# A change to a kernel

A Trainium2 kernel in raw Bass. Each change is traced through the code before it is run; then its result is given, and at the end why.

## The inputs

From the reference program:

~~~python
D_MODEL = 1024
BATCH = 1
SEQ = 512
DEPTH = 1
CHUNK = 64
Q_BLOCK = 128
D_CONV = D_MODEL // 2
CONV_WIDTH = 31
N_DIFF_HEADS = 4
DIFF_HEAD_DIM = 64
VALUE_HEAD_DIM = 2 * DIFF_HEAD_DIM
D_ATTN = N_DIFF_HEADS * VALUE_HEAD_DIM
D_IN = 2 * D_CONV + 3 * D_ATTN
REL_BUCKETS = 32
REL_MAX_DIST = 128
N_EXPERTS = 32
TOP_K = 4
D_FF = D_MODEL
SWIGLU_LIMIT = 7.0
SWIGLU_ALPHA = 1.702
MOE_BLOCK = 128
EPS = 1e-5
kernel_name = "hybrid_conv_diffattn_moe_block"
_drawn_inputs = setup_inputs
def setup_inputs(seed: int = 0) -> dict:
    key = jax.random.key(seed)
    ks = jax.random.split(key, 21)
    f32 = jnp.float32
    def nrm(k, shape, scale):
        return jax.random.normal(k, shape, f32) * scale
    return {
        "x": nrm(ks[0], (BATCH, SEQ, D_MODEL), 1.0),
        "norm_mix_g": 1.0 + nrm(ks[1], (DEPTH, D_MODEL), 0.02),
        "w_in": nrm(ks[2], (DEPTH, D_MODEL, D_IN), D_MODEL ** -0.5),
        "conv_w": nrm(ks[3], (DEPTH, CONV_WIDTH, D_CONV), CONV_WIDTH ** -0.5),
        "conv_b": nrm(ks[4], (DEPTH, D_CONV), 0.01),
        "conv_ln_g": 1.0 + nrm(ks[5], (DEPTH, D_CONV), 0.02),
        "conv_ln_b": nrm(ks[6], (DEPTH, D_CONV), 0.01),
        "q_norm_g": 1.0 + nrm(ks[7], (DEPTH, 2, DIFF_HEAD_DIM), 0.02),
        "k_norm_g": 1.0 + nrm(ks[8], (DEPTH, 2, DIFF_HEAD_DIM), 0.02),
        "lambda_qk": nrm(ks[9], (DEPTH, 4, DIFF_HEAD_DIM), 0.1),
        "subln_g": 1.0 + nrm(ks[10], (DEPTH, VALUE_HEAD_DIM), 0.02),
        "rel_bias": nrm(ks[11], (REL_BUCKETS, N_DIFF_HEADS), 0.5),
        "w_out": nrm(ks[12], (DEPTH, D_CONV + D_ATTN, D_MODEL), (D_CONV + D_ATTN) ** -0.5),
        "norm_ffn_g": 1.0 + nrm(ks[13], (DEPTH, D_MODEL), 0.02),
        "router_w": nrm(ks[14], (DEPTH, D_MODEL, N_EXPERTS), D_MODEL ** -0.5),
        "router_b": nrm(ks[15], (DEPTH, N_EXPERTS), 0.01),
        "w_gate_up": nrm(ks[16], (DEPTH, N_EXPERTS, D_MODEL, 2 * D_FF), D_MODEL ** -0.5),
        "b_gate_up": nrm(ks[17], (DEPTH, N_EXPERTS, 2 * D_FF), 0.01),
        "w_down": nrm(ks[18], (DEPTH, N_EXPERTS, D_FF, D_MODEL), D_FF ** -0.5),
        "b_down": nrm(ks[19], (DEPTH, N_EXPERTS, D_MODEL), 0.01),
    }
def setup_inputs(seed=0):
    import zlib
    import numpy as np
    out = dict(_drawn_inputs(seed))
    spreads = {}
    factors = {'conv_b': 3.393, 'conv_ln_b': 3.882, 'router_b': 3.047, 'b_gate_up': 8.0, 'b_down': 8.0}
    for name, (base, spread) in spreads.items():
        noise = np.random.default_rng([zlib.crc32(name.encode()), seed]).standard_normal(out[name].shape)
        drawn = base * np.exp(spread * noise) if base else spread * noise
        out[name] = __import__('jax').numpy.asarray(drawn.astype(out[name].dtype))
    for name, factor in factors.items():
        out[name] = (out[name] * factor).astype(out[name].dtype)
    return out
~~~

## The kernel

This version passes the check below. Parts that the changes do not touch are left out, as marked.

~~~python
import math
from contextlib import ExitStack
import concourse.bass as bass
from concourse import mybir
F32 = mybir.dt.float32
F32R = mybir.dt.float32r
I32 = mybir.dt.int32
U32 = mybir.dt.uint32
ALU = mybir.AluOpType
ACT = mybir.ActivationFunctionType
AX = mybir.AxisListType
P = 128
S, D = 512, 1024
T, KT = S // P, D // P
DC = 512
TAPS = 31
H, DH, DV = 4, 64, 128
BUCKETS, CHUNK = 32, 64
E, TOPK, FF = 32, 4, 1024
# ... lines 20 to 25 left out
STATIC = 3
HALF_SLOTS = 64
HALVES_N = 15
FULLS_N = E - STATIC - HALVES_N
OVER = 20
FULL_COLS = E + OVER + 4
HALF_COLS = HALVES_N + OVER + 5
FULL_AT, HALF_AT = STATIC + HALVES_N - 1, STATIC - 1
NOWHERE = 1 << 20
REL = S + P
CW = 2048
RING, FRONT_RING, HI = 12, 6, 3
N_FRONT = 14
AHEAD = 3
PER_ITEM = 12
UP, DOWN = 8, 4
PE_TAPS, FIRST_TAPS = 24, 16
def bucket_onehot():
    import numpy as np
    half = BUCKETS // 2
# ... lines 46 to 58 left out
def build(nc, x, norm_mix_g, w_in, conv_w, conv_b, conv_ln_g, conv_ln_b, q_norm_g, k_norm_g,
# ... lines 60 to 62 left out
    with ctx:
        base = (nc.sbuf_base + 63) // 64 * 64
        def at(name, shape, dt, offset):
            return nc.alloc_sbuf_tensor_at(name, shape, dt, offset=base + offset)
        def sem(name):
            return ctx.enter_context(nc.semaphore(name))
# ... lines 69 to 71 left out
        c0 = (RING + HI) * CW * 4
# ... lines 73 to 79 left out
        ones_r = at("ones_r", [P, P], F32R, c0 + 1536)
        expert_of = at("expert_of", [P, P], F32, c0 + 2560)
        sel_up = at("sel_up", [P, P], F32R, c0 + 3072)
# ... lines 83 to 89 stand in the diff
        gmix, cb = vecs[:, 0:8], vecs[:, 8:12]
# ... lines 91 to 95 left out
        stat = at("stat", [P, 48], F32, c0 + 6176)
        ss1, rstd1 = stat[:, 0:4], stat[:, 4:8]
        ss2, rstd2 = stat[:, 8:12], stat[:, 12:16]
# ... lines 99 to 114 stand in the diff
        xs = at("xs", [P, T, D], F32, up + 16384)
# ... lines 116 to 138 left out
        prob = at("prob", [P, 2, 2, S], F32, r0 + 74240)
# ... lines 140 to 146 stand in the diff
        qk_rstd = at("qk_rstd", [P, 2, 32], F32, c0 + 3328)
        att = at("att", [P, 2, 8], F32, c0 + 3584)
        inv_sum = at("inv_sum", [P, T * H], F32, c0 + 3648)
# ... lines 150 to 152 left out
        k0 = r0 + 78336
        lg = at("lg", [P, T, E], F32, k0)
        onehj = at("onehj", [P, T, TOPK, E], F32, r0 + 36864)
        lgT = at("lgT", [P, P], F32, r0 + 65536)
# ... lines 157 to 177 stand in the diff
        xT_hi = at("xT_hi", [P, KT, P], F32R, r0 + 20480)
# ... lines 179 to 195 left out
        psum = ctx.enter_context(nc.psum_tensor("psum", [P, 8 * 512], F32))
        def bank(i, n=1):
# ... lines 198 to 204 stand in the diff
        slot_loaded = [sem(f"slot_loaded{s}") for s in range(RING)]
# ... lines 206 to 212 stand in the diff
        tab_ready, brow_done, brow_evac, bias_masked, = (
# ... lines 214 to 224 left out
        scores_done, max_ready, exp_done, pd_ready = (
            sem("scores_done"), sem("max_ready"), sem("exp_done"), sem("pd_ready"))
# ... lines 227 to 229 left out
            sem("oT_done"), sem("oT_hi"), sem("mix_attn"), sem("tile_done"), sem("h1_conv"))
# ... lines 231 to 249 stand in the diff
        xgT_done, xgT_hi, xgT_ready = sem("xgT_done"), sem("xgT_hi"), sem("xgT_ready")
# ... lines 251 to 253 left out
        aT_done, aT_hi_done, aT_ready, y_ready = (
            sem("aT_done"), sem("aT_hi_done"), sem("aT_ready"), sem("y_ready"))
        gd_ready, gdT_done, bias_dn_done, bias_dn_added, bhl_one = (
            sem("gd_ready"), sem("gdT_done"), sem("bias_dn_done"), sem("bias_dn_added"),
            sem("bhl_one"))
        pool_passed = sem("pool_passed")
# ... lines 260 to 263 left out
        rows_chosen = sem("rows_chosen")
# ... lines 265 to 288 left out
        LOGITS, RANKS, GROUPS = (2, 3, 2, 4), (2, 3, 3, 5), P // E
        units = [(qb, h) for qb in range(T) for h in range(H)]
# ... lines 291 to 302 left out
        def half(p):
            return 2 * p + 1 if isinstance(p, int) else p * 2 + 1
# ... lines 305 to 314 left out
        def _(sp):
# ... lines 316 to 398 left out
            def expert_at(table_i, index):
                return sp.value_load(table_i[0:1, bass.ds(index, 1)], min_val=0, max_val=E - 1)
# ... lines 401 to 422 left out
        def _(pool):
            n = 0
            def const(ins):
                nonlocal n
                n += 1
                ins.then_inc(consts, 1)
                pool.wait_ge(consts, n)
            const(nc.gpsimd.memset(ident[:, :], 0.0))
            const(nc.gpsimd.memset(tri[:, :], 1.0))
            const(nc.gpsimd.affine_select(out=ident[:, :], in_=ident[:, :], compare_op=ALU.not_equal,
                                          fill=1.0, base=0, pattern=[[-1, P]], channel_multiplier=1))
            const(nc.gpsimd.affine_select(out=tri[:, :], in_=tri[:, :], compare_op=ALU.is_gt,
                                          fill=0.0, base=0, pattern=[[1, P]], channel_multiplier=-1))
# ... lines 436 to 448 stand in the diff
            const(nc.gpsimd.memset(key_row[:, 0:STATIC], -float(NOWHERE // 2)))
            for b in range(3):
# ... lines 451 to 465 stand in the diff
                smalls += 1
# ... lines 467 to 477 left out
# ... lines 478 to 491 stand in the diff
            pool.wait_ge(chunk_used, N_FRONT)
            for b in range(3):
                nc.gpsimd.iota(e96[b * E:(b + 1) * E, :], pattern=[[0, P]], base=0, channel_multiplier=1,
                               allow_small_or_imprecise_dtypes=True).then_inc(numbers_ready, 1)
                late += 1
                pool.wait_ge(numbers_ready, late)
            last_token = pool.to_reg(S - 1)
            last_half = pool.to_reg(2 * S - 1)
            def gather(n, index):
                if isinstance(n, int) and n == 1:
                    pool.wait_ge(hn_stored, 16 * T)
                    pool.wait_ge(xg_cleared, 1)
                else:
                    pool.wait_ge(xgT_done, n * 2)
                pool.sem_inc(pool_passed, 1)
                pool.indirect_dma_start(
# ... lines 508 to 537 stand in the diff
            pool.wait_ge(numbers_ready, late + 2)
            for b in range(4):
# ... lines 540 to 545 stand in the diff
                pool.wait_ge(y_scattered, (n + 1) * 16)
                pool.sem_inc(y_free, 1)
            def scatter_full(n, place):
                pool.wait_ge(y_ready, n + 1)
                pool.sem_inc(pool_passed, 1)
                pool.indirect_dma_start(
                    out=out, out_offset=bass.IndirectOffsetOnAxis(ap=slots[:, place, TOKEN], axis=0),
                    in_=y_sb[:, :], in_offset=None, bounds_check=last_token,
                    oob_is_err=False, compute_op=ALU.add).then_inc(y_scattered, 16)
                landed(n)
            def scatter_half(n):
                pool.wait_ge(y_ready, n + 1)
                pool.sem_inc(pool_passed, 1)
                pool.indirect_dma_start(
                    out=out_halves, out_offset=bass.IndirectOffsetOnAxis(ap=slots[:, HALF_OUT, TOKEN], axis=0),
# ... lines 561 to 634 stand in the diff
        def _(act):
# ... lines 636 to 681 left out
            def diagonals(first, last):
                act.wait_ge(cw_ready, 1)
                act.wait_ge(chunk_used, 6 if last <= FIRST_TAPS else 8)
                for w in range(first, last):
                    place = diag[:, w, :] if w < FIRST_TAPS else diag_late[:, w - FIRST_TAPS, :]
# ... lines 687 to 994 left out
        def _(dve):
            steps = 0
            def link(ins):
                nonlocal steps
                steps += 1
                ins.then_inc(dve_step, 1)
                dve.wait_ge(dve_step, steps)
            TT = nc.vector.tensor_tensor
            TS = nc.vector.tensor_scalar
            STT = nc.vector.scalar_tensor_tensor
            COPY = nc.vector.tensor_copy
# ... lines 1006 to 1037 left out
            TS(qg, qg, SCALE, None, ALU.mult).then_inc(qg_scaled, 1)
            TT(rw[:, :, :], rw[:, :, :], gffn_k.unsqueeze(2).to_broadcast([P, KT, E]), ALU.mult).then_inc(rw_scaled, 1)
            def gated(c):
                dve.wait_ge(g_sig, c + 1)
                TT(u_pad[:, c, PAD:], bank(U_BANK[c]), sig_g[:, c, :], ALU.mult).then_inc(conv_in, 1)
            tap = 0
            def conv(count):
                nonlocal tap
# ... lines 1046 to 1052 stand in the diff
                        TS(acc[:, c, :], u_pad[:, c, 0:S], cw_sb[:, c, 0:1], cb[:, c:c + 1], ALU.mult,
                           ALU.add).then_inc(conv_dve, 1)
                    else:
                        dve.wait_ge(conv_dve, dve_taps.index((c, w - 1)) + 1)
                        STT(out=acc[:, c, :], in0=u_pad[:, c, w:w + S], scalar=cw_sb[:, c, w:w + 1],
                            in1=acc[:, c, :], op0=ALU.mult, op1=ALU.add).then_inc(conv_dve, 1)
# ... lines 1059 to 1241 left out
            def choose(t):
# ... lines 1243 to 1252 left out
                link(nc.vector.tensor_reduce(out=mask[:, t, 0, :], in_=ones_of.rearrange("p j e -> p e j"),
                                             axis=AX.X, op=ALU.add))
                COPY(mask_r[:, t, :], mask[:, t, 0, :]).then_inc(mask_ready, 1)
                COPY(mask[:, t, 1:3, :], mask[:, t, 0:1, :].to_broadcast([P, 2, E])).then_inc(mask_copied, 1)
            def position(t):
# ... lines 1258 to 1279 stand in the diff
            def down_bias_low():
                dve.wait_ge(bias_dn_hi, 1)
                low = slice(2 * E, 3 * E)
                TT(b_dhl[low, :], b_dn[low, :], b_dhl[low, :].bitcast(F32), ALU.subtract).then_inc(bias_dn_split, 1)
# ... lines 1284 to 1325 left out
            position(3)
# ... lines 1327 to 1333 stand in the diff
            def order():
# ... lines 1335 to 1341 stand in the diff
                key, rank, first, limit, flag = (f96[0:96, c:c + 1] for c in (0, 1, 2, 3, 4))
                link(TS(key, n, float(E), key_col[0:96], ALU.mult, ALU.add))
                link(STT(out=keys[:, :], in0=bank(4)[0:96, 132:132 + E], scalar=float(E), in1=key_row[0:96, :], op0=ALU.mult,
# ... lines 1345 to 1352 left out
                COPY(table[:, 72:73], flag).then_inc(tables_ready, 1)
                TS(table[:, 0:E], iota_e[0:96, :], rank, first, ALU.is_equal, ALU.mult).then_inc(tables_ready, 1)
# ... lines 1355 to 1381 stand in the diff
                    STT(out=low[:, half * 4:half * 4 + 4, :], in0=bank(6 + half).rearrange("p (k c) -> p k c", k=4),
                        scalar=1.0 / ALPHA, in1=high[:, half * 4:half * 4 + 4, :].bitcast(F32), op0=ALU.mult,
                        op1=ALU.subtract).then_inc(aT_ready, 1)
            def pick(n, numbers, of):
                if not (isinstance(n, int) and n == 0):
                    dve.wait_ge(up_done, n)
                TS(sel_up[:, :], numbers[:, :], of, None, ALU.is_equal).then_inc(sel_up_ready, 1)
# ... lines 1389 to 1415 left out
            def xT_half_out(p):
                dve.wait_ge(xg_halfT_done, p)
                COPY(xT_half[:, :, :], bank(7).rearrange("p (k c) -> p k c", k=4)).then_inc(xT_half_ready, 1)
            def first_steps(b):
                if b == 1:
                    lo_item(b, UP + 0)
                    lo_item(b, UP + 1)
# ... lines 1423 to 1434 stand in the diff
                clip_full(b + 1, b + 1)
# ... lines 1436 to 1441 left out
            def beside_full(p):
# ... lines 1443 to 1454 stand in the diff
                    act_full(2)
                    dve.wait_ge(numbers_ready, 11)
# ... lines 1457 to 1473 left out
            items()
# ... lines 1475 to 1480 stand in the diff
            dve.wait_ge(bias_dn_split, 1)
# ... lines 1482 to 1495 left out
        def _(pe):
            MM = nc.tensor.matmul
# ... lines 1498 to 1742 left out
            def ranks_of_earlier(t):
# ... lines 1744 to 1747 left out
                if t == 3:
                    pe.wait_ge(h1_done, T)
                for s in range(t):
                    pe.wait_ge(mask_ready, s + 1)
                    MM(bank(RANKS[t])[:, 0:E], ones_r[:, :], mask_r[:, s, :], start=(s == 0), stop=False)
            def ranks(t):
                pe.wait_ge(mask_ready, t + 1)
                MM(bank(RANKS[t])[:, 0:E], tri_r[:, :], mask_r[:, t, :], start=(t == 0), stop=True).then_inc(rank_done, 1)
# ... lines 1756 to 1762 stand in the diff
            def first_rows(t, half):
                pe.wait_ge(rows_chosen, t + 1)
                pe.wait_ge(hn_ready, t + 1)
                if t == 0:
                    pe.wait_ge(h1_done, T - 1)
# ... lines 1768 to 1809 left out
            def counts():
# ... lines 1811 to 1815 left out
                for t in range(T):
# ... lines 1817 to 1826 stand in the diff
            def turn_gates():
                pe.wait_ge(gd_ready, 1)
# ... lines 1829 to 1852 left out
            def turn_half(p):
                pe.wait_ge(xg_half_loaded, p * 16)
                for k in range(4):
                    ins = nc.tensor.transpose(bank(7)[:, k * P:(k + 1) * P], xg_half[:, k * P:(k + 1) * P], ident[:, :])
                ins.then_inc(xg_halfT_done, 1)
# ... lines 1858 to 1900 left out
            def use_full(n, number):
                pe.wait_ge(lo_ready, n + 1)
                place = (number - UP + 38) % HI if number < 2 * UP else (number - 2 * UP + 46) % HI
# ... lines 1904 to 1929 left out
            def use_down(body, number, j):
                pe.wait_ge(lo_ready, chunk(body, number) + 1)
                W_hi, W_lo = whi[:, hi_of(number), :], wlo[:, slot(number), :]
                for kk in range(2):
                    k = 2 * j + kk
                    for o in range(2):
                        cols = slice(kk * D + o * 512, kk * D + (o + 1) * 512)
# ... lines 1937 to 1942 stand in the diff
                    if b == 0 and k == 4:
                        pe.wait_ge(xgT_ready, 4)
                    if b == 1 and k == 0:
# ... lines 1946 to 1952 stand in the diff
                if b == 0:
                    transpose_xg(2)
                else:
                    pe.wait_ge(aT_ready, 2 * (b + 1))
                    turn_half(1)
                pe.wait_ge(aT_ready, 2 * (b + 1))
# ... lines 1959 to 1965 stand in the diff
                pe.wait_ge(lin_ready, full(p))
                pe.wait_ge(xgT_ready, p * 2 + 6)
# ... lines 1968 to 1980 stand in the diff
# ... lines 1981 to 1987 left out
# ... lines 1988 to 1993 stand in the diff
# ... lines 1994 to 2042 left out
        args.append(nc.dram_tensor(name, a.shape, mybir.dt.from_np(a.dtype), kind="ExternalInput").ap())
# ... lines 2044 to 2047 left out
~~~

## The check

Each version is built for the chip and then run in the instruction-level simulator with its race detector on. The run must end, and the outputs must be finite and agree with the reference within bounds. A version can fail by a data race, a semaphore race, a deadlock, NaN or inf, wrong values, a read of memory that it has not written, or a refusal by the build. The simulator fills memory that was never written with NaN and refuses most reads of bytes that still belong to an earlier tile.

## Change 1, to the kernel above

~~~diff
--- before.py
+++ after.py
@@ -83,7 +83,6 @@
         rw = at("rw", [P, KT, E], F32, c0 + 4096)
         rb = at("rb", [P, E], F32, c0 + 5120)
         iota_e = at("iota_e", [P, E], F32, c0 + 5248)
-        row_e = at("row_e", [P, E], F32, c0 + 5376)
         cw_sb = at("cw_sb", [P, 4, TAPS], F32, c0 + 5504)
         vecs = at("vecs", [P, 40], F32, c0 + 6016)
         thr = vecs[:, 28:29]
@@ -99,16 +98,17 @@
         so, rstdo = stat[:, 16:32], stat[:, 32:48]
         full_e = at("full_e", [P, FULL_COLS], F32, c0 + 6368)
         full_e_i = at("full_e_i", [1, FULL_COLS], I32, c0 + 6592)
-        full_row_i = at("full_row_i", [1, FULL_COLS], I32, c0 + 6816)
+        full_off = at("full_off", [P, FULL_COLS], F32, c0 + 6816)
         last_pair_i = at("last_pair_i", [1, 1], I32, c0 + 7040)
         half_e = at("half_e", [P, HALF_COLS], F32, c0 + 4608)
         half_e_i = at("half_e_i", [1, HALF_COLS], I32, c0 + 4768)
-        half_row_i = at("half_row_i", [1, HALF_COLS], I32, c0 + 4928)
+        half_off = at("half_off", [P, HALF_COLS], F32, c0 + 4928)
+        place = at("place", [P, P], F32, c0 + 5504)
         expert_half = at("expert_half", [P, P], F32, c0 + 4096)
         key_row = at("key_row", [P, E], F32, c0 + 3840)
         key_col, upper = vecs[:, 38:39], vecs[:, 39:40]
         slots = at("slots", [P, 12, 2], I32, c0 + 7072)
-        FULL_OUT, FULL_IN, HALF_IN, HALF_INDEX, HALF_OUT = 2, 3, 4, 5, 6
+        FULL_OUT, FULL_IN, HALF_IN, HALF_OUT = 2, 3, 4, 5
         r0 = c0 + 7168
         up = FRONT_RING * CW * 4
         bias_raw = at("bias_raw", [P, H, S], F32, up)
@@ -140,7 +140,6 @@
         conv_hi = at("conv_hi", [P, 4, S], F32R, r0 + 66048)
         conv_lo = at("conv_lo", [P, 4, S], F32R, 4 * CW * 4)
         ln_tmp = at("ln_tmp", [P, 4, S], F32, 4 * CW * 4)
-        no_token = at("no_token", [P, P, 2], I32, r0 + 66048)
         cw_raw = at("cw_raw", [TAPS, DC], F32, r0 + 58880)
         lprod = at("lprod", [P, 2, DH], F32, r0 + 57856)
         qk_ss = at("qk_ss", [P, 2, 32], F32, c0 + 3072)
@@ -157,21 +156,21 @@
         fold = at("fold", [P, E], F32, c0 + 3712)
         prod = at("prod", [P, T, TOPK, E], F32, r0 + 38912)
         mask = at("mask", [P, T, 3, E], F32, k0 + 1536)
-        mask_r = at("mask_r", [P, T, E], F32R, c0 + 5504)
+        mask_r = at("mask_r", [P, T, E], F32R, k0 + 1024)
         gates = at("gates", [P, T, 16], F32, k0 + 3200)
-        dest = at("dest", [P, T, TOPK], I32, k0 + 3456)
-        payload = at("payload", [P, T, TOPK, 2], I32, k0 + 3520)
+        chosen_gate = at("chosen_gate", [P, T, TOPK], F32, k0 + 3520)
         idx8 = at("idx8", [P, 8], U32, k0 + 3776)
         top8 = at("top8", [P, T, 8], F32, k0 + 3808)
         f96 = at("f96", [P, 24], F32, k0 + 3936)
         slot0_i = at("slot0_i", [P, 4], I32, k0 + 4096)
         e96 = at("e96", [96, P], F32, r0 + 28672)
+        place_half = at("place_half", [P, P], F32, r0 + 61440)
         table = at("table", [96, 80], F32, r0 + 60416)
         keys = at("keys", [96, E], F32, r0 + 60736)
         smaller = at("smaller", [96, E], F32, r0 + 60864)
-        place_no = at("place_no", [P, AHEAD, P], F32, r0 + 16384)
         pos = at("pos", [P, T, E], F32, k0 + 512)
-        token_no = at("token_no", [P, T], F32, k0 + 1024)
+        told = at("told", [P, 4, T, 2], F32, k0 + 3072)
+        listing = [at("listing_a", [P, 2, T, P], F32, r0 + 74240), at("listing_b", [P, 2, T, P], F32, r0 + 36864)]
         sel_rows = at("sel_rows", [P, T, P], F32, r0 + 17920)
         sel0 = at("sel0", [P, T, AHEAD - 1, P], F32, r0 + 45056)
         xg = at("xg", [P, D], F32, r0 + 16384)
@@ -198,7 +197,6 @@
             return psum[:, i * 512:(i + n) * 512]
         bias_rows = nc.dram_tensor("bias_rows", [H, P * REL], F32).ap()
         hn_rows = nc.dram_tensor("hn_rows", [S, D], F32).ap()
-        slot_table = nc.dram_tensor("slot_table", [E * S + P, 2], I32).ap()
         hn_halves = hn_rows.rearrange("s (a d) -> (s a) d", a=2)
         out_halves = out.rearrange("s (a d) -> (s a) d", a=2)
         x_loaded = [sem(f"x_loaded{t}") for t in range(T)]
@@ -206,7 +204,7 @@
         tab_loaded, gmix_loaded, small_loaded = sem("tab_loaded"), sem("gmix_loaded"), sem("small_loaded")
         g_ffn_loaded, braw_loaded = sem("g_ffn_loaded"), sem("braw_loaded")
         bias_stored, bias_loaded = sem("bias_stored"), sem("bias_loaded")
-        table_filled, hn_stored = sem("table_filled"), sem("hn_stored")
+        hn_stored = sem("hn_stored")
         consts, dve_step, act_step = sem("consts"), sem("dve_step"), sem("act_step")
         xs_done, xT_done, uhi_done, u_ready = (
             sem("xs_done"), sem("xT_done"), sem("uhi_done"), sem("u_ready"))
@@ -231,19 +229,18 @@
         mean_done, centred, squared, var_done, std_done, normed, silu_done, mix_conv = (
             sem("mean_done"), sem("centred"), sem("squared"), sem("var_done"), sem("std_done"),
             sem("normed"), sem("silu_done"), sem("mix_conv"))
-        out_done, h1_done, payload_made = sem("out_done"), sem("h1_done"), sem("payload_made")
+        out_done, h1_done = sem("out_done"), sem("h1_done")
         ss2_done, hn_ready, hnT_done, hnT_evac, logits_done = (
             sem("ss2_done"), sem("hn_ready"), sem("hnT_done"), sem("hnT_evac"), sem("logits_done"))
-        top_ready, gate_exp, mask_ready, rank_done, pay_ready, rows_scattered = (
-            sem("top_ready"), sem("gate_exp"), sem("mask_ready"), sem("rank_done"), sem("pay_ready"),
-            sem("rows_scattered"))
+        top_ready, gate_exp, mask_ready, rank_done = (
+            sem("top_ready"), sem("gate_exp"), sem("mask_ready"), sem("rank_done"))
+        list_chosen, list_done, listed = sem("list_chosen"), sem("list_done"), sem("listed")
         numbers_ready, tables_ready, sort_step, items_ready = (
             sem("numbers_ready"), sem("tables_ready"), sem("sort_step"), sem("items_ready"))
         bhl_hi, bhl_ready, bhl_moved, b_dn_loaded = sem("bhl_hi"), sem("bhl_ready"), sem("bhl_moved"), sem("b_dn_loaded")
         sel0_ready, slot0_done, slot0_ready = sem("sel0_ready"), sem("slot0_done"), sem("slot0_ready")
-        first_slots = sem("first_slots")
-        xg_cleared, full_list, half_list, xg_loaded, list_step, gates_ready, y_scattered, y_free = (
-            sem("xg_cleared"), sem("full_list"), sem("half_list"), sem("xg_loaded"), sem("list_step"),
+        xg_cleared, xg_loaded, list_moved, gates_ready, y_scattered, y_free = (
+            sem("xg_cleared"), sem("xg_loaded"), sem("list_moved"),
             sem("gates_ready"), sem("y_scattered"), sem("y_free"))
         xg_half_loaded, xg_halfT_done, xT_half_ready = sem("xg_half_loaded"), sem("xg_halfT_done"), sem("xT_half_ready")
         sig_half_ready, aT_half_done, aT_half_ready = sem("sig_half_ready"), sem("aT_half_done"), sem("aT_half_ready")
@@ -436,13 +433,9 @@
             const(nc.gpsimd.memset(u_pad[:, :, 0:PAD], 0.0))
             const(nc.gpsimd.memset(inv_dc[:, :], 1.0 / DC))
             const(nc.gpsimd.memset(ones[:, :], 1.0))
-            const(nc.gpsimd.memset(no_token[:, :, 0:1], NOWHERE))
-            const(nc.gpsimd.memset(no_token[:, :, 1:2], 0))
             for b in range(3):
                 const(nc.gpsimd.memset(thr[b * E:(b + 1) * E], float(P * (b + 1))))
             const(nc.gpsimd.iota(iota_e[:, :], pattern=[[1, E]], base=0, channel_multiplier=0,
-                                 allow_small_or_imprecise_dtypes=True))
-            const(nc.gpsimd.iota(row_e[:, :], pattern=[[S, E]], base=0, channel_multiplier=0,
                                  allow_small_or_imprecise_dtypes=True))
             const(nc.gpsimd.iota(key_row[:, :], pattern=[[1, E]], base=0, channel_multiplier=0,
                                  allow_small_or_imprecise_dtypes=True))
@@ -451,15 +444,12 @@
                 const(nc.gpsimd.iota(key_col[b * E:(b + 1) * E, :], pattern=[[0, 1]], base=0, channel_multiplier=1,
                                      allow_small_or_imprecise_dtypes=True))
                 const(nc.gpsimd.memset(key_col[b * E:b * E + STATIC, :], -float(NOWHERE)))
-            const(nc.gpsimd.memset(upper[0:64, :], 0.0))
-            const(nc.gpsimd.memset(upper[64:P, :], 1.0))
+            const(nc.gpsimd.memset(upper[0:64, :], 2.0 * NOWHERE))
+            const(nc.gpsimd.memset(upper[64:P, :], 2.0 * NOWHERE + 1.0))
             for b in range(4):
                 const(nc.gpsimd.iota(expert_of[b * E:(b + 1) * E, :], pattern=[[0, P]], base=0,
                                      channel_multiplier=1, allow_small_or_imprecise_dtypes=True))
             consts_total[0] = n
-            pool.dma_start(slot_table[0:E * S, :].rearrange("(p r) c -> p (r c)", p=P),
-                           no_token[:, :, :].rearrange("p r c -> p (r c)")).then_inc(table_filled, 16)
-            pool.dma_start(slot_table[E * S:E * S + P, :], no_token[:, 0, :]).then_inc(table_filled, 16)
             smalls = 0
             def small(dst, src):
                 nonlocal smalls
@@ -478,14 +468,12 @@
             small(rw[:, :, :], router_w.rearrange("(k p) e -> p k e", p=P))
             small(rb[:, :], router_b.partition_broadcast(P))
             small_total[0] = smalls
-            pool.wait_ge(pd_ready, len(units))
-            nc.gpsimd.iota(payload[:, :, :, 0], pattern=[[P, T], [0, TOPK]], base=0,
-                           channel_multiplier=1).then_inc(payload_made, 1)
             pool.wait_ge(chunk_used, N_FRONT - 2)
-            nc.gpsimd.iota(place_no[:, :, :], pattern=[[S, AHEAD], [1, P]], base=0, channel_multiplier=0,
+            nc.gpsimd.iota(place[:, :], pattern=[[1, P]], base=1, channel_multiplier=0,
                            allow_small_or_imprecise_dtypes=True).then_inc(numbers_ready, 1)
             pool.wait_ge(numbers_ready, 1)
-            nc.gpsimd.iota(token_no[:, :], pattern=[[P, T]], base=-NOWHERE, channel_multiplier=1,
+            pool.wait_ge(pd_ready, len(units))
+            nc.gpsimd.iota(told[:, :, :, 0], pattern=[[0, 4], [P, T]], base=-NOWHERE, channel_multiplier=1,
                            allow_small_or_imprecise_dtypes=True).then_inc(numbers_ready, 1)
             pool.wait_ge(numbers_ready, 2)
             late = 2
@@ -508,30 +496,19 @@
                     out=xg[:, :], out_offset=None, in_=hn_rows,
                     in_offset=bass.IndirectOffsetOnAxis(ap=index, axis=0), bounds_check=last_token,
                     oob_is_err=False).then_inc(xg_loaded, 16)
-            def scatter_rows(t):
-                pool.wait_ge(pay_ready, 1)
-                for j in range(TOPK):
-                    pool.indirect_dma_start(
-                        out=slot_table, out_offset=bass.IndirectOffsetOnAxis(ap=dest[:, t, j:j + 1], axis=0),
-                        in_=payload[:, t, j, :], in_offset=None, bounds_check=E * S - 1,
-                        oob_is_err=False).then_inc(rows_scattered, 16)
             pool.wait_ge(logits_done, T)
             pool.wait_ge(bhl_ready, 2)
             pool.dma_start(b_hl[:, :], b_split[:, :]).then_inc(bhl_moved, 16)
             for t in range(T):
                 pool.wait_ge(rows_chosen, t + 1)
                 for e in range(1, AHEAD):
-                    nc.gpsimd.tensor_scalar(out=sel0[:, t, e - 1, :], in0=place_no[:, e, :], scalar1=pos[:, t, e:e + 1],
-                                            scalar2=mask[:, t, 0, e:e + 1], op0=ALU.is_equal, op1=ALU.mult).then_inc(sel0_ready, 1)
+                    nc.gpsimd.tensor_scalar(out=sel0[:, t, e - 1, :], in0=place[:, :], scalar1=pos[:, t, e:e + 1],
+                                            scalar2=None, op0=ALU.is_equal).then_inc(sel0_ready, 1)
             pool.wait_ge(xgT_done, 2)
             pool.wait_ge(sel0_ready, T * (AHEAD - 1))
             nc.gpsimd.memset(xg[:, :], 0.0).then_inc(xg_cleared, 1)
             pool.wait_ge(slot0_ready, 1)
             gather(1, slot0_i[:, 1:2])
-            for t in range(T):
-                scatter_rows(t)
-            gather(2, slot0_i[:, 2:3])
-            pool.wait_ge(rows_scattered, 16 * T * TOPK)
             nc.gpsimd.memset(expert_half[0:64, 64:P], -1.0).then_inc(numbers_ready, 1)
             pool.wait_ge(numbers_ready, late + 1)
             nc.gpsimd.memset(expert_half[64:P, 0:64], -1.0).then_inc(numbers_ready, 1)
@@ -540,6 +517,8 @@
                 nc.gpsimd.iota(expert_half[b * E:(b + 1) * E, b // 2 * 64:b // 2 * 64 + 64], pattern=[[0, 64]], base=0,
                                channel_multiplier=1, allow_small_or_imprecise_dtypes=True).then_inc(numbers_ready, 1)
                 pool.wait_ge(numbers_ready, late + 3 + b)
+            nc.gpsimd.iota(place_half[:, :], pattern=[[0, 2], [1, HALF_SLOTS]], base=1, channel_multiplier=0,
+                           allow_small_or_imprecise_dtypes=True).then_inc(numbers_ready, 1)
             COPY = nc.gpsimd.tensor_copy
             TOKEN, GATE = slice(0, 1), slice(1, 2)
             def landed(n):
@@ -561,74 +540,55 @@
                     in_=y_half[:, :], in_offset=None, bounds_check=last_half,
                     oob_is_err=False, compute_op=ALU.add).then_inc(y_scattered, 16)
                 landed(n)
-            def load_full_list(p):
-                row = pool.value_load(full_row_i[0:1, bass.ds(p + FULL_AT, 1)], min_val=0, max_val=E * S)
-                pool.dma_start(slots[:, FULL_IN, :], slot_table[bass.ds(row, P), :]).then_inc(full_list, 16)
-            def load_half_list(p):
-                row = pool.value_load(half_row_i[0:1, bass.ds(p, 1)], min_val=0, max_val=E * S)
-                for part in range(2):
-                    pool.dma_start(slots[part * 64:(part + 1) * 64, HALF_IN, :],
-                                   slot_table[bass.ds(row, HALF_SLOTS), :]).then_inc(half_list, 16)
             def gather_half(p):
-                pool.wait_ge(half_list, p * 32)
-                pool.sem_inc(pool_passed, 1)
-                nc.gpsimd.tensor_scalar(out=slots[:, HALF_INDEX, TOKEN], in0=slots[:, HALF_IN, TOKEN], scalar1=2.0,
-                                        scalar2=upper, op0=ALU.mult, op1=ALU.add).then_inc(list_step, 1)
-                pool.wait_ge(list_step, 1 if isinstance(p, int) else p * 5 - 6)
+                pool.wait_ge(listed, 2 if isinstance(p, int) else p * 2 + 2)
                 if not isinstance(p, int):
                     pool.wait_ge(xg_halfT_done, p - 1)
                 pool.sem_inc(pool_passed, 1)
                 pool.indirect_dma_start(
                     out=xg_half[:, :], out_offset=None, in_=hn_halves,
-                    in_offset=bass.IndirectOffsetOnAxis(ap=slots[:, HALF_INDEX, TOKEN], axis=0), bounds_check=last_half,
+                    in_offset=bass.IndirectOffsetOnAxis(ap=slots[:, HALF_IN, TOKEN], axis=0), bounds_check=last_half,
                     oob_is_err=False).then_inc(xg_half_loaded, 16)
             def move_half(p):
                 pool.wait_ge(xg_half_loaded, p * 16)
                 pool.sem_inc(pool_passed, 1)
-                COPY(slots[:, HALF_OUT, TOKEN], slots[:, HALF_INDEX, TOKEN]).then_inc(list_step, 1)
-                COPY(slots[:, HALF_OUT, GATE].bitcast(F32), slots[:, HALF_IN, GATE].bitcast(F32)).then_inc(list_step, 1)
-                pool.wait_ge(list_step, 3 if isinstance(p, int) else p * 5 - 2)
+                COPY(slots[:, HALF_OUT, TOKEN], slots[:, HALF_IN, TOKEN]).then_inc(list_moved, 1)
+                COPY(slots[:, HALF_OUT, GATE].bitcast(F32), slots[:, HALF_IN, GATE].bitcast(F32)).then_inc(list_moved, 1)
+                pool.wait_ge(list_moved, 2 if isinstance(p, int) else p * 4 - 2)
                 pool.sem_inc(gates_ready, 1)
             def move_full(p):
                 pool.wait_ge(xg_loaded, (p + 2) * 16)
                 pool.sem_inc(pool_passed, 1)
-                COPY(slots[:, FULL_OUT, TOKEN], slots[:, FULL_IN, TOKEN]).then_inc(list_step, 1)
-                COPY(slots[:, FULL_OUT, GATE].bitcast(F32), slots[:, FULL_IN, GATE].bitcast(F32)).then_inc(list_step, 1)
-                pool.wait_ge(list_step, p * 5 + 1)
+                COPY(slots[:, FULL_OUT, TOKEN], slots[:, FULL_IN, TOKEN]).then_inc(list_moved, 1)
+                COPY(slots[:, FULL_OUT, GATE].bitcast(F32), slots[:, FULL_IN, GATE].bitcast(F32)).then_inc(list_moved, 1)
+                pool.wait_ge(list_moved, p * 4)
                 pool.sem_inc(gates_ready, 1)
             pool.sem_inc(y_free, 1)
-            for n in range(STATIC):
-                pool.dma_start(slots[:, n, :], slot_table[n * S:n * S + P, :]).then_inc(first_slots, 16)
-            pool.wait_ge(items_ready, 1)
-            last = pool.value_load(last_pair_i[0:1, 0:1], min_val=HALVES_N, max_val=HALVES_N + OVER)
-            load_half_list(1)
-            load_full_list(1)
-            pool.wait_ge(first_slots, 16 * STATIC)
-            pool.sem_inc(gates_ready, STATIC)
+            gather(2, slot0_i[:, 2:3])
+            pool.wait_ge(listed, 2)
+            pool.sem_inc(gates_ready, 1)
             for t in range(T):
                 pool.wait_ge(bias_dn_added, t + 1)
                 pool.dma_start(out[t * P:(t + 1) * P, :], h1[:, t, :]).then_inc(out_stored, 16)
             pool.wait_ge(out_stored, 16 * T)
             gather_half(1)
-            pool.wait_ge(full_list, 16)
+            last = pool.value_load(last_pair_i[0:1, 0:1], min_val=HALVES_N, max_val=HALVES_N + OVER)
+            scatter_full(0, 0)
+            pool.wait_ge(listed, 5)
+            pool.sem_inc(gates_ready, 2)
             gather(3, slots[:, FULL_IN, TOKEN])
-            scatter_full(0, 0)
             scatter_full(1, 1)
             move_half(1)
-            load_half_list(2)
             with pool.Fori(1, last) as p:
-                gather_half(p + 1)
                 scatter_full(full(p) - 2, FULL_OUT)
                 move_full(p)
-                load_full_list(p + 1)
-                pool.wait_ge(full_list, (p + 1) * 16)
+                gather_half(p + 1)
+                pool.wait_ge(listed, p * 2 + 5)
                 gather(p + 3, slots[:, FULL_IN, TOKEN])
                 scatter_half(half(p))
                 move_half(p + 1)
-                load_half_list(p + 2)
             scatter_full(half(last) - 1, FULL_OUT)
             scatter_half(half(last))
-            pool.wait_ge(half_list, last * 32 + 32)
             pool.wait_ge(xg_loaded, last * 16 + 32)
             pool.sem_inc(pool_passed, 1)
         @block.scalar
@@ -1046,7 +1006,6 @@
                 for c, w in dve_taps[tap:tap + count]:
                     if tap == 0:
                         dve.wait_ge(cw_ready, 1)
-                        dve.wait_ge(table_filled, 32)
                     if w == 0:
                         dve.wait_ge(conv_in, c + 1)
                     if w == 0:
@@ -1258,22 +1217,13 @@
                 dve.wait_ge(rank_done, t + 1)
                 if t == 0:
                     dve.wait_ge(numbers_ready, 2)
-                link(TT(pos[:, t, :], bank(RANKS[t])[:, 0:E], row_e[:, :], ALU.add))
-                TS(sel_rows[:, t, :], place_no[:, 0, :], pos[:, t, 0:1], mask[:, t, 0, 0:1], ALU.is_equal,
-                   ALU.mult).then_inc(rows_chosen, 1)
-            def place():
-                link(TT(prod[:, :, :, :], onehj[:, :, :, :], pos[:, :, :].unsqueeze(2).to_broadcast([P, T, TOPK, E]), ALU.mult))
-                link(nc.vector.tensor_reduce(out=gates[:, :, 12:16], in_=prod[:, :, :, :], axis=AX.X, op=ALU.add))
-                link(COPY(dest[:, :, :], gates[:, :, 12:16]))
+                link(STT(out=pos[:, t, :], in0=bank(RANKS[t])[:, 0:E], scalar=1.0, in1=mask[:, t, 0, :], op0=ALU.add, op1=ALU.mult))
+                TS(sel_rows[:, t, :], place[:, :], pos[:, t, 0:1], None, ALU.is_equal).then_inc(rows_chosen, 1)
+            def dense_gates():
                 dve.wait_ge(gate_exp, T)
                 link(nc.vector.reciprocal(gates[:, :, 6:7], gates[:, :, 5:6]))
-                dve.wait_ge(payload_made, 1)
-                TT(payload[:, :, :, 1].bitcast(F32), gates[:, :, 0:4], gates[:, :, 6:7].to_broadcast([P, T, TOPK]),
-                   ALU.mult).then_inc(pay_ready, 1)
-            def dense_gates():
-                dve.wait_ge(pay_ready, 1)
-                link(TT(prod[:, :, :, :], onehj[:, :, :, :],
-                        payload[:, :, :, 1].bitcast(F32).unsqueeze(3).to_broadcast([P, T, TOPK, E]), ALU.mult))
+                link(TT(chosen_gate[:, :, :], gates[:, :, 0:4], gates[:, :, 6:7].to_broadcast([P, T, TOPK]), ALU.mult))
+                link(TT(prod[:, :, :, :], onehj[:, :, :, :], chosen_gate[:, :, :].unsqueeze(3).to_broadcast([P, T, TOPK, E]), ALU.mult))
                 link(nc.vector.tensor_reduce(out=mask[:, :, 0, :], in_=prod[:, :, :, :].rearrange("p t j e -> p t e j"),
                                              axis=AX.X, op=ALU.add))
                 COPY(mask[:, :, 1:3, :], mask[:, :, 0:1, :].to_broadcast([P, T, 2, E])).then_inc(gd_ready, 1)
@@ -1327,7 +1277,6 @@
             split_xgT(0)
             lo_item(0, 1)
             lo_item(0, 2)
-            place()
             lo_item(0, 3)
             dve.wait_ge(slot0_done, 1)
             TS(slot0_i[:, 1:AHEAD], bank(4)[:, 497:496 + AHEAD], float(NOWHERE), None, ALU.add).then_inc(slot0_ready, 1)
@@ -1335,7 +1284,10 @@
                 nc.vector.memset(full_e[:, E + OVER:FULL_COLS], 0.0).then_inc(tables_ready, 1)
                 nc.vector.memset(half_e[:, HALVES_N + 1:HALF_COLS], 0.0).then_inc(tables_ready, 1)
                 nc.vector.memset(half_e_i[0:1, HALVES_N + 1:HALF_COLS], 0).then_inc(tables_ready, 1)
-                nc.vector.memset(half_row_i[0:1, HALVES_N + 1:HALF_COLS], E * S).then_inc(tables_ready, 1)
+                nc.vector.memset(half_off[:, HALVES_N + 1:HALF_COLS], float(NOWHERE)).then_inc(tables_ready, 1)
+                nc.vector.memset(half_off[:, 0:HALVES_N + 1], 0.0).then_inc(tables_ready, 1)
+                nc.vector.memset(full_off[:, 0:E], 0.0).then_inc(tables_ready, 1)
+                nc.vector.memset(full_off[:, E + OVER:FULL_COLS], 0.0).then_inc(tables_ready, 1)
                 dve.wait_ge(hn_stored, 16 * T)
                 dve.wait_ge(sort_step, 1)
                 n = bank(4)[0:96, 128:129]
@@ -1355,27 +1307,38 @@
                 TT(f96[0:96, 5:6], flag, limit, ALU.mult).then_inc(tables_ready, 1)
             def places():
                 dve.wait_ge(sort_step, 2)
-                dve.wait_ge(tables_ready, 7)
+                dve.wait_ge(tables_ready, 10)
                 link(COPY(f96[0:96, 6:7], bank(4)[0:96, 128:129]))
                 for c, value in ((E, f96[0:96, 4:5]), (E + OVER, f96[0:96, 5:6])):
                     TS(table[:, c:c + OVER], iota_e[0:96, 0:OVER], f96[0:96, 6:7], value, ALU.is_equal,
                        ALU.mult).then_inc(tables_ready, 1)
             def items():
                 dve.wait_ge(sort_step, 3)
-                of_rank, offsets = bank(5)[:, 128:128 + E + OVER], bank(5)[0:1, 192:192 + OVER]
+                of_rank = bank(5)[:, 128:128 + E + OVER]
                 halves = bank(5)[:, 128 + HALF_AT:128 + HALF_AT + HALVES_N + 1]
                 COPY(full_e[:, 0:E + OVER], of_rank).then_inc(tables_ready, 1)
                 COPY(half_e[:, 0:HALVES_N + 1], halves).then_inc(tables_ready, 1)
                 COPY(half_e_i[0:1, 0:HALVES_N + 1], halves[0:1, :]).then_inc(tables_ready, 1)
-                TS(half_row_i[0:1, 0:HALVES_N + 1], halves[0:1, :], float(S), None, ALU.mult).then_inc(tables_ready, 1)
+                COPY(full_off[:, E:E + OVER], bank(5)[:, 192:192 + OVER]).then_inc(tables_ready, 1)
                 TS(last_pair_i[0:1, 0:1], bank(5)[0:1, 192 + OVER:193 + OVER], float(HALVES_N), None, ALU.add).then_inc(tables_ready, 1)
-                dve.wait_ge(tables_ready, 14)
-                TS(full_row_i[0:1, :], full_e[0:1, :], float(S), None, ALU.mult).then_inc(tables_ready, 1)
-                dve.wait_ge(tables_ready, 15)
-                STT(out=full_row_i[0:1, E:E + OVER], in0=full_e[0:1, E:E + OVER], scalar=float(S), in1=offsets, op0=ALU.mult,
-                    op1=ALU.add).then_inc(tables_ready, 1)
-                dve.wait_ge(tables_ready, 16)
+                dve.wait_ge(tables_ready, 17)
                 COPY(full_e_i[0:1, :], full_e[0:1, :]).then_inc(items_ready, 1)
+            def expert_at(table_i, index):
+                return dve.value_load(table_i[0:1, bass.ds(index, 1)], min_val=0, max_val=E - 1)
+            def choose_list(b, expert, offset, of_half):
+                own = slice(expert, expert + 1) if isinstance(expert, int) else bass.ds(expert, 1)
+                where = pos[:, :, own]
+                STT(out=listing[b // 2][:, b % 2, :, :], in0=(place_half if of_half else place)[:, :].unsqueeze(1).to_broadcast([P, T, P]),
+                    scalar=offset, in1=where.to_broadcast([P, T, P]), op0=ALU.add, op1=ALU.is_equal)
+                COPY(told[:, b, :, 1:2], mask[:, :, 0, own]).then_inc(list_chosen, 1)
+            def list_full(n, to, col):
+                dve.wait_ge(list_done, n)
+                TS(slots[:, to, 0:1], bank(5)[:, col:col + 1], float(NOWHERE), None, ALU.add)
+                COPY(slots[:, to, 1:2].bitcast(F32), bank(5)[:, col + 1:col + 2]).then_inc(listed, 1)
+            def list_half(n, col):
+                dve.wait_ge(list_done, n)
+                TS(slots[:, HALF_IN, 0:1], bank(5)[:, col:col + 1], 2.0, upper, ALU.mult, ALU.add)
+                COPY(slots[:, HALF_IN, 1:2].bitcast(F32), bank(5)[:, col + 1:col + 2]).then_inc(listed, 1)
             def split_aT(n, high=aT_hi, low=aT_lo):
                 for half in range(2):
                     dve.wait_ge(aT_hi_done, n * 2 + half + 1)
@@ -1423,12 +1386,23 @@
                     dve.wait_ge(aT_done, 2 * b)
                 act_full(b)
                 lo_item(b, UP + 2)
+                if b == 0:
+                    list_full(2, 0, 0)
+                    list_half(2, 2)
+                else:
+                    choose_list(2, 1, 0.0, False)
+                    choose_list(3, 2, 0.0, False)
+                    choose_list(0, expert_at(full_e_i, FULL_AT + 1), full_off[:, FULL_AT + 1:FULL_AT + 2], False)
                 lo_item(b, UP + 3)
                 pick(b + 1, expert_of, iota_e[:, b + 1:b + 2])
                 for k in range(4, UP):
                     lo_item(b, UP + k)
                     if b == 0:
                         add_down_bias(k - 4)
+                if b == 1:
+                    list_full(5, 1, 0)
+                    list_full(5, FULL_OUT, 2)
+                    list_full(5, FULL_IN, 4)
                 split_aT(b)
                 lo_item(b, 2 * UP + 0)
                 lo_item(b, 2 * UP + 1)
@@ -1443,12 +1417,19 @@
                 for k in range(3):
                     lo_of(full_chunk(p, k), UP + k)
                 pick(full(p), expert_of, full_e[:, bass.ds(p + FULL_AT, 1)])
+                choose_list(1, expert_at(half_e_i, p + 1), half_off[:, bass.ds(p + 1, 1)], True)
+                choose_list(0, expert_at(full_e_i, p + FULL_AT + 1), full_off[:, bass.ds(p + FULL_AT + 1, 1)], False)
                 for k in range(3, UP):
                     lo_of(full_chunk(p, k), UP + k)
+                    if k == 5:
+                        dve.wait_ge(list_moved, p * 4 - 2)
+                        list_half(p * 2 + 5, 0)
                 clip_full(full(p), p + 2)
                 dve.wait_ge(aT_half_done, p)
                 act_full(full(p))
                 xT_half_out(p + 1)
+                dve.wait_ge(list_moved, p * 4)
+                list_full(p * 2 + 5, FULL_IN, 2)
             def beside_half(p):
                 if isinstance(p, int) and p == 0:
                     dve.wait_ge(aT_done, 2 * 2)
@@ -1475,6 +1456,11 @@
             lo_item(0, 7)
             dense_gates()
             pick(0, expert_of, iota_e[:, 0:1])
+            dve.wait_ge(items_ready, 1)
+            dve.wait_ge(gd_ready, 1)
+            dve.wait_ge(numbers_ready, 12)
+            choose_list(0, 0, 0.0, False)
+            choose_list(1, expert_at(half_e_i, 1), half_off[:, 1:2], True)
             lo_item(0, UP + 0)
             down_bias_low()
             split_half(1, 0)
@@ -1756,7 +1742,7 @@
             def first_slots_of(t):
                 for e in range(1, AHEAD):
                     pe.wait_ge(sel0_ready, (AHEAD - 1) * t + e)
-                    ins = MM(bank(4)[:, 496 + e:497 + e], sel0[:, t, e - 1, :], token_no[:, t:t + 1],
+                    ins = MM(bank(4)[:, 496 + e:497 + e], sel0[:, t, e - 1, :], told[:, 0, t, 0:1],
                              start=(t == 0 and e == 1), stop=(t == T - 1 and e == AHEAD - 1))
                 if t == T - 1:
                     ins.then_inc(slot0_done, 1)
@@ -1817,10 +1803,10 @@
                     ins = MM(bank(4)[0:96, 132:132 + E], ones[:, 0:96], mask[:, t, 0, :], start=(t == 0), stop=(t == T - 1))
                 ins.then_inc(sort_step, 1)
             def prefix():
-                pe.wait_ge(tables_ready, 5)
+                pe.wait_ge(tables_ready, 8)
                 MM(bank(4)[0:96, 128:129], tri[0:96, 0:96], table[:, 72:73], start=True, stop=True).then_inc(sort_step, 1)
             def item_table():
-                pe.wait_ge(tables_ready, 9)
+                pe.wait_ge(tables_ready, 12)
                 pe.wait_ge(numbers_ready, 5)
                 MM(bank(5)[:, 128:128 + E + OVER], e96[:, :], table[:, 0:E + OVER], start=True, stop=True)
                 MM(bank(5)[:, 192:193 + OVER], ones[0:96, :], table[:, E + OVER:73], start=True, stop=True).then_inc(sort_step, 1)
@@ -1937,6 +1923,11 @@
                         ins = split_mm(bank(4 + o), aT_hi[:, k, :], aT_lo[:, k, :], W_hi[:, cols], W_lo[:, cols],
                                        first=(k == 0), last=(k == KT - 1))
                 ins.then_inc(chunk_used, 1)
+            def make_list(n, b, col):
+                pe.wait_ge(list_chosen, n)
+                for t in range(T):
+                    ins = MM(bank(5)[:, col:col + 2], listing[b // 2][:, b % 2, t, :], told[:, b, t, :], start=(t == 0), stop=(t == T - 1))
+                ins.then_inc(list_done, 1)
             def first_steps(b):
                 pe.wait_ge(lin_ready, b + 1)
                 for k in range(UP):
@@ -1946,7 +1937,17 @@
                         pe.wait_ge(xgT_ready, 6)
                     if k == 6:
                         transpose_act(b)
+                    if b == 0 and k == 1:
+                        make_list(1, 0, 0)
+                        make_list(2, 1, 2)
+                    if b == 1 and k == 5:
+                        pe.wait_ge(y_ready, 1)
+                        make_list(3, 2, 0)
+                        make_list(4, 3, 2)
+                        make_list(5, 0, 4)
                     use_up(b, UP + k, k)
+                    if b == 0 and k == 3:
+                        pe.wait_ge(listed, 2)
                     if b == 0 and 3 <= k < 3 + T:
                         bias_down(k - 3)
                 bias_up(b + 1)
@@ -1959,7 +1960,7 @@
                 if b == 0:
                     pe.wait_ge(bias_dn_added, T)
                 else:
-                    pe.wait_ge(y_ready, 1)
+                    pe.wait_ge(listed, 5)
                 for j in range(DOWN):
                     use_down(b, 2 * UP + j, j)
             def up_full(p):
@@ -1968,13 +1969,17 @@
                 for k in range(UP):
                     if k == 2:
                         turn_half_act(half(p))
+                    if k == 4:
+                        pe.wait_ge(y_ready, half(p))
+                        make_list(p * 2 + 4, 1, 0)
+                        make_list(p * 2 + 5, 0, 2)
                     use_up_full(p, k)
                 bias_up(full(p))
             def down_half(p):
-                turn_half(p + 1)
                 pe.wait_ge(aT_half_ready, p)
-                pe.wait_ge(y_ready, half(p))
                 for j in range(DOWN):
+                    if j == 2:
+                        turn_half(p + 1)
                     use_down_half(half(p), j)
             def up_half(p):
                 n = full(p) + 1
@@ -1988,6 +1993,7 @@
             def down_full(p):
                 transpose_xg(p + 3)
                 pe.wait_ge(y_ready, full(p))
+                pe.wait_ge(listed, p * 2 + 5)
                 for j in range(DOWN):
                     use_down_full(p, j)
             pe.wait_ge(xgT_ready, 2)
~~~

### Trace

1. The hunks, in order.
   - Allocations: `row_e`, `full_row_i`, `half_row_i`, `no_token`, `place_no`, `token_no`, `dest` and `payload` go. `full_off`, `half_off`, `place`, `place_half`, `told`, `listing` and `chosen_gate` come. `mask_r` moves to `k0 + 1024`.
   - DRAM `slot_table` and its semaphores go. `list_chosen`, `list_done`, `listed` and `list_moved` come.
   - Pool: the constants shrink, the scatters and list loads go, `upper` gains 2·NOWHERE, and the loop is reordered.
   - DVE: `pos` becomes rank+1 masked. `choose_list`, `list_full` and `list_half` are new, and the `tables_ready` counts change.
   - PE: `make_list` writes bank 5, and the waits before the down products move.

2. Bytes near k0. `lg` is k0..512, `pos` 512..1024, `mask_r` 1024..1536, `mask` 1536..3072, `told` (4·4·2·4 = 128 B) 3072..3200 and `gates` 3200..3456. `chosen_gate` takes 3520..3584. `listing_a` takes 4096 B from r0+74240 and ends at r0+78336, exactly k0. `listing_b` is r0+36864..40960, over `onehj` and `prod`. Their last readers are in `dense_gates`, linked on DVE before the b=2 write. The printed allocations do not collide; later overlays in the omitted lines cannot be judged.

3. `place` is at c0+5504..6016, over `cw_sb` (496 B); `vecs` starts at 6016. Pool now writes it after `chunk_used` 12, before the `pd_ready` wait. Can a conv tap still read `cw_sb`? The front has 10 chunks of w_in and 4 of w_out. Twelve used means two of w_out were consumed, and names such as `h1_conv` suggest these are the conv half, which needs every tap finished. The deciding PE order is left out. `told` lies in `prob`, and its iota keeps `pool.wait_ge(pd_ready, len(units))`.

4. `half_off` is 160 B at c0+4928..5088, inside old `rw` like `half_e`, and has the footprint of the old `half_row_i`. `full_off` is 224 B, 6816..7040, ending at `last_pair_i`. Both fit.

5. `tables_ready`: seven memsets, then the flag COPY makes 8, which `prefix` awaits. `table[:, 0:E]` and f96 column 5 make 10, as `places` awaits. Two more make 12 for `item_table`. Five in `items` make 17. All agree.

6. `numbers_ready`: place 1, told 2, e96 up to 5, memsets 7, four iotas 11, `place_half` 12. DVE's `dve.wait_ge(numbers_ready, 12)` matches, and the old wait for 11 still holds. Pool reaches 12 after `gather(1)`, which needs `slot0_ready` and `xgT_done` 2, both earlier than DVE's new wait. `gather(2)`, needing `xgT_done` 4, now comes after, so it cannot hold DVE back.

7. Values. `tri` holds 1 for j > p, so the rank is exclusive; `pos` = rank+1 if chosen, else 0. `place` runs from 1 to 128, so unchosen tokens never match and dropping the mask factor in `sel0` is sound. `listing` is (place + offset == pos). The product yields token−NOWHERE or 0; adding NOWHERE gives the token, or NOWHERE where empty. The half form gives 2(token−NOWHERE)+2·NOWHERE+{0,1}, and an empty slot is 2^21, above `last_half`. These are exact below 2^24. Offsets in bank 5 now serve all partitions because `ones[0:96, :]` gives 128 output rows. Half columns from 16 on hold NOWHERE and match nothing. Indices reach 52 of 56 and 35 of 40 at most.

8. Counters. `list_chosen`: 2 before the first steps, 5 after b=1, then two per trip. PE waits 1, 2, 3, 4, 5, then `p*2+4` and `p*2+5`: 6 and 7 at p=1, 8 and 9 at p=2. `list_done` follows. `listed`: 2, 5, then 6 from `list_half` and 7 from `list_full` at p=1. Pool's `gather_half(2)` awaits 6 and `gather(4)` awaits 7. `list_moved`: `move_half(1)` 2, `move_full(1)` 4, `move_half(2)` 6; waits `p*4` and `p*4-2` agree, also at p=last−1.

9. Can `listing` or `told` be rewritten while PE reads? b=0 is reused in `first_steps(1)` after DVE awaited `list_done` 2. At p=1, b=1 was read by list 2 and b=0 by list 5, both awaited. Each later trip has awaited `p*2+5`. `first_slots_of` reads only column 0 of `told`, whereas DVE writes column 1.

10. In `choose_list` the STT carries no increment; the following COPY does. The Trainium skill's PSUM page calls the VectorE queue strict FIFO, and its VectorE page has the next op held until the pipe empties. The two writes are independent of one another, so they need no wait between them, and by the strict FIFO the cross-engine signal on the second covers the first. The same holds for `list_full` with Pool as reader.

11. Slots overwritten early? HALF_IN is rewritten after `list_moved` 4p−2, hence after gather and copies; FULL_IN after 4p. FULL_OUT is read by `scatter_full(2p)` and `landed` before `move_full(p)`. Static gates: `gates_ready` rises by 1 after `listed` 2, then by 2 after `listed` 5. That suits items 0, 1 and 2.

12. Bank 5. Lists 1 and 2 run at b=0, k=1, after `items` has read bank 5. PE awaits `listed` 2 before `bias_down`. At b=1, `y_ready` 1 precedes the lists and `listed` 5 precedes the down product. In the loop, `y_ready` half(p) precedes them and `listed` 2p+5 precedes `down_full`. `down_half` runs in between with the full list unread: `list_full` comes after `xT_half_out(p+1)`, which needs `turn_half(p+1)` at j=2. That is safe only if the half product avoids bank 5. Its body is left out; y_half carries half rows, so one bank (512 columns) suffices. A second list's `start` clears bits, not data, as the PSUM page states.

13. Deadlock, p=1. PE at k=4 awaits `y_ready` 3, which needs `scatter_full(1,1)` landed. That comes after `gather(3)` (`listed` 5, `xgT_done` 6), and neither needs `up_full`. DVE at k=5 awaits list 7, issued at k=4. Pool runs `scatter_full(2)`, `move_full(1)`, `gather_half(2)` on `listed` 6, which lets `turn_half(2)` run at j=2. DVE then gives 7, `gather(4)` loads, and `down_full(1)` transposes. No printed cycle. Whether ACT reaches the y evacuation before a high half needing chunk k≥4 used is in omitted lines; with HI=3, halves up to k+2 are reachable.

14. Removed waits: `table_filled` guarded `no_token`, gone with its DMA. `items_ready` on Pool is covered by `listed` 2, since DVE awaits `items_ready` before the first list. `payload_made` and `pay_ready` go with their buffer.

15. Weighed: no printed count, address or value fails. The riskiest new access is the unread full list in bank 5 during `down_half`; the printed line protecting it against full-width writers is `pe.wait_ge(listed, p * 2 + 5)`. The early `place` write rests on `pool.wait_ge(chunk_used, N_FRONT - 2)`. A pass is the forecast, with a race or a hidden ACT-order deadlock as the remainder.

Verdict before the run: it passes the check (chance of passing: 75 in 100).

### Result

The version passed the check.

## Why change 1 passed

A near version failed with a data race:

~~~text
PsumBankConflict: PSUM bank conflict (core 0): DVE READ(psum) and the earlier PE WRITE(psum) both use PSUM bank 5, partitions 0-31, and nothing orders them: the earlier instruction is PE instruction #1233 and engine DVE is only synchronized with PE instructions through #1229.
Prior Instruction I-4439 :  PE Matmult out=[dt.float32@psum_set+2562:[[4096, 128], [1, 2]]] in=[dt.float32@told_135_set+14:[[32, 128], [1, 2]], dt.float32@listing_a_136_set+896:[[1024, 128], [1, 128]]] start_tensor_calc=False stop_tensor_calc=True tile_size=(128, 128) tile_position=(0, 0)  update:S[list_done]++1
[cut]
~~~

From that version to this one:

~~~diff
--- before.py
+++ after.py
@@ -1388,5 +1388,5 @@
                 lo_item(b, UP + 2)
                 if b == 0:
-                    list_full(1, 0, 0)
+                    list_full(2, 0, 0)
                     list_half(2, 2)
                 else:
@@ -1401,6 +1401,6 @@
                         add_down_bias(k - 4)
                 if b == 1:
-                    list_full(3, 1, 0)
-                    list_full(4, FULL_OUT, 2)
+                    list_full(5, 1, 0)
+                    list_full(5, FULL_OUT, 2)
                     list_full(5, FULL_IN, 4)
                 split_aT(b)
@@ -1424,5 +1424,5 @@
                     if k == 5:
                         dve.wait_ge(list_moved, p * 4 - 2)
-                        list_half(p * 2 + 4, 0)
+                        list_half(p * 2 + 5, 0)
                 clip_full(full(p), p + 2)
                 dve.wait_ge(aT_half_done, p)
~~~

The riskiest place is bank 5, where PE builds several lists back to back in different columns and DVE reads them out.

In the near version `list_full(1, 0, 0)` waited only for `list_done` 1. PE runs `make_list(2, 1, 2)` directly after list 1. The message's writer, at `listing_a` offset 896, `told` offset 14 and columns 2 and 3 of bank 5, is the t=3 matmul of that second list. DVE was synchronized through #1229, four matmuls before #1233, which is the end of list 1. The reader is not printed; it is likely the read of column 0 in `list_full(1, 0, 0)`.

Disjoint columns do not help. The rule, from the message and the PSUM page alike, is that two engines must be ordered per bank and 32-partition quadrant.

Here `list_full(2, 0, 0)` waits for the last list of its group. `list_full(5, 1, 0)`, `list_full(5, FULL_OUT, 2)` and `list_half(p * 2 + 5, 0)` do the same for the other two groups. The message shows only the first place; a failure at the other two is not run.

In the other direction, `pe.wait_ge(listed, 2)`, `pe.wait_ge(listed, 5)` and `pe.wait_ge(listed, p * 2 + 5)` hold back the printed later users.

The trace in hindsight. The forecast was right. Steps 8, 9 and 12 carried it, but they checked counts, buffer reuse and later users of bank 5. None asked whether DVE reads one list while PE writes the next in the same bank; step 9 met `list_done` 2 only as protection for `listing`.

Step 10 is false in "has the next op held until the pipe empties": the VectorE page says a next op that is not held starts earlier, and that DRAIN is not a data-visibility fence. The simulator accepts the signal on the second op; the chip is not run.

Steps 3, 12 and 13 rested on left-out lines: the conv order, the bank of the half product and the ACT order. The pass settles these for the simulator.

To carry over. When one engine fills several column ranges of a PSUM bank back to back and another reads them, check that each read waits for the last write of the group, not only for its own columns.
